# A change to a kernel

A Trainium2 kernel in Tile. Each change is traced through the code before it is run; then its result is given, and at the end why.

## The reference

~~~python
import math
import jax, jax.numpy as jnp
from jax import lax
import numpy as np
D_MODEL = 1024
BATCH = 1
SEQ = 512
DEPTH = 1
DEC_BATCH = 1
DEC_SEQ = 1024
PAST_LEN = 128
HEAD_DIM = 64
N_Q_HEADS = 8
N_KV_HEADS = 2
GROUP = N_Q_HEADS // N_KV_HEADS
ATTN_W = N_Q_HEADS * HEAD_DIM
KV_W = N_KV_HEADS * HEAD_DIM
POOL_WINDOWS = (2, 4, 8, 16)
POOL_CH = 128
POOL_W = POOL_CH * len(POOL_WINDOWS)
MIX_W = ATTN_W + POOL_W
IN_W = ATTN_W + 2 * KV_W + POOL_W
D_FF = 4 * D_MODEL
PLE_DIM = 256
GRID_W = 64
ROPE_THETA = 10000.0
ROPE_PAIRS = HEAD_DIM // 4
Q_BLOCK = 128
EPS = 1e-6
kernel_name = "hybrid_gqa_pool_encoder"
def _rmsnorm(x, g):
    xf = x.astype(jnp.float32)
    y = xf * lax.rsqrt(jnp.mean(xf * xf, axis=-1, keepdims=True) + EPS)
    return (y * g.astype(jnp.float32)).astype(x.dtype)
def _grid_angles(T):
    rows = T // GRID_W
    row = jnp.repeat(jnp.arange(rows, dtype=jnp.float32), GRID_W)
    col = jnp.tile(jnp.arange(GRID_W, dtype=jnp.float32), rows)
    inv_freq = ROPE_THETA ** (-jnp.arange(ROPE_PAIRS, dtype=jnp.float32) / ROPE_PAIRS)
    return row[:, None] * inv_freq[None, :], col[:, None] * inv_freq[None, :]
def _rope_half(x, ang):
    x1, x2 = x[..., :ROPE_PAIRS], x[..., ROPE_PAIRS:]
    c = jnp.cos(ang)[None, :, None, :]
    s = jnp.sin(ang)[None, :, None, :]
    return jnp.concatenate([x1 * c - x2 * s, x2 * c + x1 * s], axis=-1)
def _axial_rope(x, ang_row, ang_col):
    xf = x.astype(jnp.float32)
    half = HEAD_DIM // 2
    y = jnp.concatenate([_rope_half(xf[..., :half], ang_row),
                         _rope_half(xf[..., half:], ang_col)], axis=-1)
    return y.astype(x.dtype)
def _attention(q, k, v, q_g, k_g):
    B, T = q.shape[0], q.shape[1]
    ang_row, ang_col = _grid_angles(T)
    q = _axial_rope(_rmsnorm(q, q_g), ang_row, ang_col)
    k = _axial_rope(_rmsnorm(k, k_g), ang_row, ang_col)
    scale = 1.0 / math.sqrt(HEAD_DIM)
    nb = T // Q_BLOCK
    qb = q.reshape(B, nb, Q_BLOCK, N_KV_HEADS, GROUP, HEAD_DIM).transpose(1, 0, 2, 3, 4, 5)
    def block(qi):
        s = jnp.einsum('bqkgd,bskd->bkgqs', qi, k).astype(jnp.float32) * scale
        p = jax.nn.softmax(s, axis=-1).astype(v.dtype)
        return jnp.einsum('bkgqs,bskd->bqkgd', p, v)
    o = lax.map(block, qb)
    return o.transpose(1, 0, 2, 3, 4, 5).reshape(B, T, ATTN_W)
def _pool_mixer(u, w_pool, pool_scale):
    B, T, C = u.shape
    uf = u.astype(jnp.float32)
    cs = jnp.concatenate([jnp.zeros((B, 1, C), jnp.float32), jnp.cumsum(uf, axis=1)], axis=1)
    t = jnp.arange(T)
    outs = []
    for g, w in enumerate(POOL_WINDOWS):
        half = w // 2
        lo = jnp.clip(t - half, 0, T)
        hi = jnp.clip(t + half, 0, T)
        csg = cs[:, :, g * POOL_CH:(g + 1) * POOL_CH]
        win_sum = jnp.take(csg, hi, axis=1) - jnp.take(csg, lo, axis=1)
        mean = win_sum / (hi - lo).astype(jnp.float32)[None, :, None]
        outs.append(mean - uf[:, :, g * POOL_CH:(g + 1) * POOL_CH])
    d = jnp.stack(outs, axis=2).astype(u.dtype)
    y = jnp.einsum('btgc,gcd->btgd', d, w_pool).reshape(B, T, C)
    return y * pool_scale
def _layer(h, p_i, norm_mix_g, w_in, q_norm_g, k_norm_g, w_pool, pool_scale, w_out,
           norm_mlp_g, w_up, w_down, norm_ple_g, w_ple_gate, w_ple_proj):
    B, T, _ = h.shape
    a = _rmsnorm(h, norm_mix_g)
    z = a @ w_in
    q = z[..., :ATTN_W].reshape(B, T, N_Q_HEADS, HEAD_DIM)
    k = z[..., ATTN_W:ATTN_W + KV_W].reshape(B, T, N_KV_HEADS, HEAD_DIM)
    v = z[..., ATTN_W + KV_W:ATTN_W + 2 * KV_W].reshape(B, T, N_KV_HEADS, HEAD_DIM)
    u = z[..., ATTN_W + 2 * KV_W:]
    o_attn = _attention(q, k, v, q_norm_g, k_norm_g)
    o_pool = _pool_mixer(u, w_pool, pool_scale)
    h = h + jnp.concatenate([o_attn, o_pool], axis=-1) @ w_out
    m = _rmsnorm(h, norm_mlp_g)
    h = h + jnp.square(jax.nn.relu(m @ w_up)) @ w_down
    gate = jax.nn.sigmoid((_rmsnorm(h, norm_ple_g) @ w_ple_gate).astype(jnp.float32)).astype(h.dtype)
    h = h + gate * (p_i @ w_ple_proj)
    return h
def _trunk(x, p, norm_mix_g, w_in, q_norm_g, k_norm_g, w_pool, pool_scale, w_out,
           norm_mlp_g, w_up, w_down, norm_ple_g, w_ple_gate, w_ple_proj, final_norm_g):
    h = x
    for i in range(DEPTH):
        h = _layer(h, p[i], norm_mix_g[i], w_in[i], q_norm_g[i], k_norm_g[i], w_pool[i],
                   pool_scale[i], w_out[i], norm_mlp_g[i], w_up[i], w_down[i],
                   norm_ple_g[i], w_ple_gate[i], w_ple_proj[i])
    return _rmsnorm(h, final_norm_g)
def setup_inputs(seed: int = 0) -> dict:
    key = jax.random.key(seed)
    ks = jax.random.split(key, 20)
    f32 = jnp.float32
    def nrm(k, shape, scale):
        return jax.random.normal(k, shape, f32) * scale
    def gain(k, shape):
        return 1.0 + 0.05 * jax.random.normal(k, shape, f32)
    return {
        "x_prompt": nrm(ks[0], (BATCH, SEQ, D_MODEL), 1.0),
        "x_sample": nrm(ks[1], (DEC_BATCH, DEC_SEQ, D_MODEL), 1.0),
        "p_prompt": nrm(ks[2], (DEPTH, BATCH, SEQ, PLE_DIM), 1.0),
        "p_sample": nrm(ks[3], (DEPTH, DEC_BATCH, DEC_SEQ, PLE_DIM), 1.0),
        "norm_mix_g": gain(ks[4], (DEPTH, D_MODEL)),
        "w_in": nrm(ks[5], (DEPTH, D_MODEL, IN_W), D_MODEL ** -0.5),
        "q_norm_g": gain(ks[6], (DEPTH, HEAD_DIM)),
        "k_norm_g": gain(ks[7], (DEPTH, HEAD_DIM)),
        "w_pool": nrm(ks[8], (DEPTH, len(POOL_WINDOWS), POOL_CH, POOL_CH), POOL_CH ** -0.5),
        "pool_scale": gain(ks[9], (DEPTH, POOL_W)),
        "w_out": nrm(ks[10], (DEPTH, MIX_W, D_MODEL), MIX_W ** -0.5),
        "norm_mlp_g": gain(ks[11], (DEPTH, D_MODEL)),
        "w_up": nrm(ks[12], (DEPTH, D_MODEL, D_FF), D_MODEL ** -0.5),
        "w_down": nrm(ks[13], (DEPTH, D_FF, D_MODEL), D_FF ** -0.5),
        "norm_ple_g": gain(ks[14], (DEPTH, D_MODEL)),
        "w_ple_gate": nrm(ks[15], (DEPTH, D_MODEL, D_MODEL), D_MODEL ** -0.5),
        "w_ple_proj": nrm(ks[16], (DEPTH, PLE_DIM, D_MODEL), PLE_DIM ** -0.5),
        "final_norm_g": gain(ks[17], (D_MODEL,)),
    }
def reference(x_prompt, x_sample, p_prompt, p_sample, norm_mix_g, w_in, q_norm_g, k_norm_g,
              w_pool, pool_scale, w_out, norm_mlp_g, w_up, w_down, norm_ple_g, w_ple_gate,
              w_ple_proj, final_norm_g):
    y_prompt = _trunk(x_prompt, p_prompt, norm_mix_g, w_in, q_norm_g, k_norm_g, w_pool, pool_scale,
                      w_out, norm_mlp_g, w_up, w_down, norm_ple_g, w_ple_gate, w_ple_proj, final_norm_g)
    y_sample = _trunk(x_sample, p_sample, norm_mix_g, w_in, q_norm_g, k_norm_g, w_pool, pool_scale,
                      w_out, norm_mlp_g, w_up, w_down, norm_ple_g, w_ple_gate, w_ple_proj, final_norm_g)
    return (y_prompt, y_sample)
_drawn_inputs = setup_inputs
def setup_inputs(seed=0):
    import zlib
    import numpy as np
    out = dict(_drawn_inputs(seed))
    spreads = {}
    factors = {'q_norm_g': 8.0, 'k_norm_g': 8.0, 'norm_ple_g': 24.969}
    for name, (base, spread) in spreads.items():
        noise = np.random.default_rng([zlib.crc32(name.encode()), seed]).standard_normal(out[name].shape)
        drawn = base * np.exp(spread * noise) if base else spread * noise
        out[name] = __import__('jax').numpy.asarray(drawn.astype(out[name].dtype))
    for name, factor in factors.items():
        out[name] = (out[name] * factor).astype(out[name].dtype)
    return out
~~~

## The kernel

This version passes the check below. Parts that the changes do not touch are left out, as marked.

~~~python
import math
from collections import deque
from contextlib import ExitStack
import concourse.bass as bass
import concourse.tile as tile
from concourse import mybir
from concourse._compat import with_exitstack
F32 = mybir.dt.float32
F32R = mybir.dt.float32r
AF = mybir.ActivationFunctionType
ALU = mybir.AluOpType
AX = mybir.AxisListType
PSUM = bass.MemoryType.PSUM
DRAM = bass.MemoryType.DRAM
NOSYNC = mybir.DependencyInfo(mybir.DependencyClass.NoSync, mybir.DependencyReason.DATA)
P = 128
D = 1024
KD = D // P
EPS = 1e-6
NQ, NKV, HD = 8, 2, 64
NH = NQ + NKV
# ... lines 22 to 25 left out
NF = 32
CH = 512
# ... lines 28 to 30 left out
def encoder_layer(ctx, tc, xT, xn, xr, pT, w1, w2, w_pool, w_out, w_up, w_down, w_gate, w_proj,
# ... lines 32 to 34 left out
    ve, sc, gp, sy = nc.vector, nc.scalar, nc.gpsimd, nc.sync
# ... lines 36 to 42 left out
    def load(dst, src):
        ins = sy.dma_start(dst, src).ins
        if last_pe[0] is not None:
            tc.add_manual_dep(ins, last_pe[0].name, NOSYNC, reason="not before its turn")
    def as32(ap):
        return ap.bitcast(F32)
    def flat(ap):
        return as32(ap).rearrange("p a b -> p (a b)" if len(ap.shape) == 3 else "p a b c -> p (a b c)")
    const = ctx.enter_context(tc.tile_pool(name="const", bufs=1))
    small = ctx.enter_context(tc.tile_pool(name="small", bufs=4))
    slots = ctx.enter_context(tc.tile_pool(name="slots", bufs=NSLOT))
    dram = ctx.enter_context(tc.tile_pool(name="dram", bufs=1, space=DRAM))
# ... lines 55 to 57 left out
    def slot(shape, dt, name):
        n = math.prod(shape[1:])
        full = slots.tile([P, SLOT], dt, tag="s", name=name)
        v = full[:, 0:n]
        if len(shape) == 3:
            v = v.rearrange("p (a b) -> p a b", a=shape[1])
        elif len(shape) == 4:
            v = v.rearrange("p (a b c) -> p a b c", a=shape[1], b=shape[2])
        return v
    def tp_ps(name):
        return pst.tile([P, CH], F32, tag="tp", name=name)
    def psum_tags(side="left", **tags):
        pool = tc.alloc_tile_pool(name="ps_" + "_".join(tags), bufs=1, space=PSUM, side=side, reuse_waits="tile")
        def get(tag, name):
            return pool.tile([P, tags[tag][0] * CH], F32, tag=tag, name=name, bufs=tags[tag][1])
# ... lines 73 to 80 left out
    def three(a, b):
        return ((a[0], b[0]), (a[0], b[1]), (a[1], b[0]))
# ... lines 83 to 86 left out
    def load_x(t, parts=(slice(0, KD),)):
        raw = slot([P, KD, P], F32, f"xt{t}")
# ... lines 89 to 91 left out
    def split_x(t, raw, part=slice(0, KD)):
        if part.start == 0:
            xt[t] = [slot([P, KD, P], F32R, f"x{t}_{i}") for i in range(2)]
        hi, lo = (x[:, part] for x in xt[t])
# ... lines 96 to 103 left out
        sc.activation(nat, nat, AF.Square, scale=1.0 / math.sqrt(D), accum_out=ss)
# ... lines 105 to 108 left out
    def load_w(k):
        raw = slot([P, D], F32, f"w1r{k}")
# ... lines 111 to 158 left out
    gple_sb = const.tile([P, KD], F32, name="gple_sb")
    load(gple_sb, g_ple)
    gmlp_sb = const.tile([P, KD], F32, name="gmlp_sb")
# ... lines 162 to 166 left out
    gp.tensor_scalar(ones_sb, as32(ones_sb), 1.0, 1.0, op0=ALU.mult, op1=ALU.mult)
# ... lines 168 to 174 left out
    for nm, g in (("q", q_g), ("k", k_g)):
# ... lines 176 to 190 left out
    def mm_k(t, k):
# ... lines 192 to 194 left out
        hi = [(i, j, 0) for j in range(3) for i in range(2)] if k == 0 and t < 2 else [(i, j, 0) for i in range(2) for j in range(3)]
        lo = [(0, j, 1) for j in range(3)]
        for i, j, w_ in (hi[:3] + lo + hi[3:] if k else hi + lo):
# ... lines 198 to 231 left out
        ve.tensor_tensor(a, qz, qz, op=ALU.mult)
        hs = small.tile([P, NH], F32, tag="hs", name=f"hs{t}", bufs=2)
        ve.tensor_reduce(hs, a, axis=AX.X, op=ALU.add)
# ... lines 235 to 237 left out
        for _ in rotary_steps(t):
# ... lines 239 to 241 left out
        ve.tensor_tensor(qz, qz, hr.unsqueeze(2).to_broadcast([P, NH, HD]), op=ALU.mult)
# ... lines 243 to 271 left out
    def turn_qk(t):
        c, b = t // 4, t % 4
        _, qd, kd, _ = ev.pop(t)
# ... lines 275 to 283 left out
        for e, (h, _) in enumerate(swap):
# ... lines 285 to 288 left out
        ve.tensor_tensor(kl, kpv, as32(kh), op=ALU.subtract)
# ... lines 290 to 294 left out
    def pool_window(c, g):
# ... lines 296 to 300 left out
        lo, hi, h = 1, W_, 1
        e.tensor_tensor(cur[:, lo:hi], src[:, lo - 1:hi - 1], src[:, lo:hi], op=ALU.add)
        yield
        while 2 * h < w:
            lo, hi = lo + h, hi - h
# ... lines 306 to 308 left out
        for at, x, here in ((PAD, 0, c != 2), (PAD + CH - h, PAD, c != 1)):
# ... lines 310 to 330 left out
        py = tp_ps(f"py{c}{g}")
        for i, (w_, d_) in enumerate(three([w[:, g, :] for w in wp], [dhl[:, 0], dhl[:, 1]])):
# ... lines 333 to 341 left out
    fill = deque()
    WO = {}
    hT = {}
# ... lines 345 to 348 left out
        raw, WO[k] = WO[k], [slot([P, D], F32R, f"wo{k}_{i}") for i in range(2)]
        sc.copy(WO[k][0], raw)
        e.tensor_tensor(WO[k][1], raw, as32(WO[k][0]), op=ALU.subtract)
    class Unit:
        def __init__(self, s, t, g):
# ... lines 354 to 357 left out
            self.sums = small.tile([P, 4, 2], F32, tag="sums", name=f"sums{self.id}", bufs=3)
# ... lines 359 to 361 left out
        def score(self, j, tag="s"):
            hq, nch = self.g * 4 + j, self.nc
            S = ps(tag, f"S{self.id}{j}") if tag == "s" else tp_ps(f"S{self.id}{j}")
# ... lines 365 to 368 left out
            nm = small.tile([P, 1], F32, tag="nm", name=f"nm{self.id}{j}")
            ve.tensor_reduce(nm, S[:, :nch * CH], axis=AX.X, op=ALU.max, negate=True)
            self.S[j] = S, nm
        def soften(self, j):
            S, nm = self.S.pop(j)
# ... lines 374 to 394 left out
        def split(self, kt):
            tp, self.pt[kt] = self.pt[kt], slot([P, 2, CH], F32R, f"pt{self.id}{kt}")
            sc.copy(self.pt[kt][:, 0], tp)
            ve.tensor_tensor(self.pt[kt][:, 1], tp, as32(self.pt[kt][:, 0]), op=ALU.subtract)
        def weigh(self, kt):
            if kt == 0:
                self.o = acc_ps("acc", f"o{self.id}")
            last = kt == self.n - 1
            v, pt = vs[self.t0 // 4 + kt // 4][:, kt % 4, self.g, :], self.pt.pop(kt)
# ... lines 404 to 406 left out
        def finish(self):
            g, o = self.g, self.o
            ob = slot([P, D], F32, f"ob{self.id}")
            oc = ob[:, 512:768].rearrange("p (i t) -> p i t", i=2)
            sc.copy(ob[0:HD, 0:512], o[HD:P])
# ... lines 412 to 414 left out
            if self.s == 0:
                en = gp
                o2 = slot([P, CH], F32, f"oc{self.id}")
                sc.copy(o2[0:HD], o[0:HD])
                ov = o2.rearrange("p (i e t) -> p i e t", i=2, e=2)
            for e in range(2):
                en.tensor_tensor(oc[e * HD:(e + 1) * HD], ov[0:HD, :, e, :], obv[0:HD, :, e, :], op=ALU.add)
            self.oc = oc
        def join(self):
            g, oc, (p, b) = self.g, self.oc, divmod(self.t, 2)
            if p not in cat:
                cat[p] = [slot([P, 4, 2 * P], F32R, f"cat{p}_{i}") for i in range(2)]
            ch, cl = (x[:, 2 * g:2 * g + 2, b * P:(b + 1) * P] for x in cat[p])
            sc.copy(ch, oc)
            gp.tensor_tensor(cl, oc, as32(ch), op=ALU.subtract)
            if g == NKV - 1 and b == 1:
                ready.extend(heads_out(p))
    prompt, busy, ending = [True], [True], [False]
    cat, yb, ready = {}, {}, []
    chores = deque()
    def wait(n):
        for _ in range(n):
            yield
    def step(n=1):
        while n and chores:
            try:
                next(chores[0])
                n -= 1
            except StopIteration:
                chores.popleft()
    def rsqrt_rows(parts, w, name):
        n = w // P
        ss = tp_ps(f"ss{name}")
        for b in range(n):
            for i, part in enumerate(parts):
                pe.matmul(ss[:, b:b + 1], part[:, b * P:(b + 1) * P], as32(ones_sb[:, 0:1]),
                          start=i == 0, stop=i == len(parts) - 1)
        r = small.tile([P, 4], F32, tag="rs", name=f"rs{name}", bufs=2)
# ... lines 453 to 463 stand in the diff
        gp.tensor_scalar(rh[:, 0, :n], r[:, :n], 1.0, 1.0, op0=ALU.mult, op1=ALU.mult)
        gp.tensor_tensor(rh[:, 1, :n], r[:, :n], as32(rh[:, 0, :n]), op=ALU.subtract)
        dg = slot([P, 2, w], F32R, f"dg{name}")
        for i in range(2):
# ... lines 468 to 473 stand in the diff
    bcs = {}
    w_d = [dram.tile([P, CH], F32, name=f"w_d{c}") for c in range(3)]
    def lagged(pairs):
        late = None
        for first, second in pairs:
            first()
            if late:
                late()
            late = second
            yield
        late()
    def halves():
        return [slice(0, 1), slice(1, 2)] if busy[0] else [slice(0, 2)]
    def squares(c, nm, out, e):
        acc = slot([P, 2, CH], F32, f"sq{nm}{c}")
        hs = halves()
        for h in hs:
            sc.activation(acc[:, h], hT[c][0][:, h], AF.Square)
        yield
        def pairs():
            for a in range(1, 4):
                sq = slot([P, 2, CH], F32, f"sq{nm}{c}{a}")
                for h in hs:
                    yield (lambda a=a, h=h, sq=sq: sc.activation(sq[:, h], hT[c][a][:, h], AF.Square),
                           lambda h=h, sq=sq: e.tensor_tensor(acc[:, h], acc[:, h], sq[:, h], op=ALU.add))
# ... lines 499 to 540 stand in the diff
        acc = out[0]
        yield from wait(1)
        sh = slot([P, 2, CH], F32R, f"sh{c}")
        sc.copy(sh[:, 0], acc[:, 0])
        gp.tensor_tensor(sh[:, 1], acc[:, 0], as32(sh[:, 0]), op=ALU.subtract)
        yield from wait(3)
        bc = tp_ps(f"w{c}")
        for i in range(2):
            pe.matmul(bc, ones_sb, sh[:, i], start=i == 0, stop=i == 1)
        ve.tensor_scalar(acc[:, 0], bc, 1.0 / D, EPS, op0=ALU.mult, op1=ALU.add)
        sy.dma_start(w_d[c], acc[:, 0])
        yield
    def load_ms(c):
        ws[c] = slot([P, CH], F32, f"w{c}")
        load(ws[c], w_d[c])
    def raise_h(c, e=ve):
        for a in range(4):
            e.tensor_tensor(hT[c][a], hT[c][a], ws[c].unsqueeze(1).to_broadcast([P, 2, CH]), op=ALU.mult)
            yield
    def invert(c):
        for b in range(4):
# ... lines 562 to 567 stand in the diff
            yield
    def stat_g(c, e):
# ... lines 570 to 582 stand in the diff
            load(flat(yb[c][g]), yT_d[c][g])
    h_d = {c: [dram.tile([P, 2, CH], F32, name=f"h_d{c}_{a}") for a in range(4)] for c in range(3)}
    away = set()
    def spill(c):
        for a in range(4):
            sy.dma_start(h_d[c][a], hT[c][a])
        away.add(c)
        yield
    def load_h(c, a, src=None):
        hT.setdefault(c, {})[a] = slot([P, 2, CH], F32, f"h{c}{a}")
        load(hT[c][a], xr[c, a] if src is None else src)
        if src is not None:
            away.discard(c)
    def pool_out(c):
        st = {}
        def piece(d, q):
            def go():
                h = hT[c][d // 2][:, d % 2]
                if q == 0:
                    st[d] = (ps if prompt[0] else acc_ps)("pp" if prompt[0] else "acc", f"pp{c}{d}")
                    if d % 2 == 0 and d < KD - 2:
                        load_h(c, d // 2 + 1)
                for g in (2 * q, 2 * q + 1):
                    ws = [w[:, d * P:(d + 1) * P] for w in WO[4 + g]]
                    for i, (w_, y_) in enumerate(three(ws, [yb[c][g][:, 0], yb[c][g][:, 1]])):
                        pe.matmul(st[d], w_, y_, start=g == 0 and i == 0, stop=g == 3 and i == 2)
                if q == 1:
                    ve.tensor_tensor(h, st[d], h, op=ALU.add)
                    if c == 2 and d % 2:
                        sy.dma_start(h_d[c][d // 2], hT[c][d // 2])
                        away.add(c)
            return go
        return [piece(d, q) for d in range(KD) for q in range(2)]
    def heads_out(p):
        c, sl = p // 2, slice(p % 2 * 2 * P, (p % 2 + 1) * 2 * P)
        def piece(d):
            def go():
                assert c not in away
                h = hT[c][d // 2][:, d % 2, sl]
                po = (ps("pp", f"po{p}{d}") if prompt[0] else ps("s", f"po{p}{d}") if ending[0] and (p == 4 or d % 2)
                      else acc_ps("acc", f"po{p}{d}"))[:, 0:2 * P]
                for k in range(4):
                    ws = [w[:, d * P:(d + 1) * P] for w in WO[k]]
                    for i, (w_, x_) in enumerate(three(ws, [x[:, k, :] for x in cat[p]])):
                        pe.matmul(po, w_, x_, start=k == 0 and i == 0, stop=k == 3 and i == 2)
# ... lines 628 to 633 stand in the diff
        def __init__(self, c, g):
            self.c, self.g, self.id = c, g, f"{c}_{g}"
            self.w = {}
        def load_up(self):
            self.raw = [slot([P, D], F32, f"wur{self.id}{i}") for i in range(2)]
            for i in range(2):
                load(self.raw[i], w_up[2 * self.g + i])
        def load_down(self):
            self.dr = [slot([P, D], F32, f"wdr{self.id}{i}") for i in range(2)]
            for i in range(2):
                load(self.dr[i], w_down[(2 * self.g + i) * P:(2 * self.g + i + 1) * P, :])
        def feed(self):
            def split(i, x):
                t = self.w[i] = slot([P, 2, CH], F32R, f"w{self.id}_{i}")
                sc.copy(t[:, 0], x)
                gp.tensor_tensor(t[:, 1], x, as32(t[:, 0]), op=ALU.subtract)
            (a11, a12), (a21, a22) = ((r[:, 0:CH], r[:, CH:D]) for r in self.raw)
            s = [slot([P, 2, CH], F32, f"ws{self.id}{i}") for i in range(2)]
            s1, s2, s3, s4 = s[0][:, 0], s[0][:, 1], s[1][:, 0], s[1][:, 1]
            split(1, a11)
            ve.tensor_tensor(s1, a21, a22, op=ALU.add)
            yield
            ve.tensor_tensor(s2, s1, a11, op=ALU.subtract)
# ... lines 657 to 661 left out
            ve.tensor_tensor(s3, a11, a21, op=ALU.subtract)
            yield
            split(7, s3)
            ve.tensor_tensor(s4, a12, s2, op=ALU.subtract)
            yield
            split(3, s4)
            yield
            split(4, a22)
            yield
        def split_down(self):
            self.wd = [[slot([P, D], F32R, f"wd{self.id}{i}{j}") for j in range(2)] for i in range(2)]
            for i in range(2):
                for h in (slice(0, CH), slice(CH, D)):
                    hi, lo = (x[:, h] for x in self.wd[i])
                    sc.copy(hi, self.dr[i][:, h])
# ... lines 677 to 683 stand in the diff
                    pe.matmul(out, w_, m_, start=fresh and k == 0 and j == 0, stop=k == 3 and j == 2,
                              skip_group_check=not fresh)
        def down(self, a):
            pd = ps("d", f"pd{self.id}{a}")
            for e in range(2):
                d = 2 * a + e
                for f in range(2):
                    ws_ = [w[:, d * P:(d + 1) * P] for w in self.wd[f]]
                    for i, (w_, x_) in enumerate(three(ws_, [self.r[f][:, 0], self.r[f][:, 1]])):
                        pe.matmul(pd[:, e * CH:(e + 1) * CH], w_, x_, start=f == 0 and i == 0, stop=f == 1 and i == 2)
            h = hT[self.c][a]
            ve.tensor_tensor(h, pd.rearrange("p (a b) -> p a b", a=2), h, op=ALU.add)
        def run(self, between, after):
            A, B = slice(0, HF), slice(HF, CH)
            u = slot([P, 4, HF], F32, f"u{self.id}")
# ... lines 699 to 702 left out
            def bank(tag, nm):
                return (tp_ps(f"{nm}{self.id}") if tag == "tp" else ps(tag, f"{nm}{self.id}"))[:, 0:HF]
            x = bank("tp", "px")
            self.product(1, x)
            sc.copy(t, x)
# ... lines 708 to 711 left out
            ve.tensor_tensor(u2, y, t, op=ALU.add)
            after(6)
            self.product(2, x, False)
            sc.activation(c1[:, A], x, AF.Relu)
# ... lines 716 to 719 left out
            ve.tensor_tensor(u4, z, u2, op=ALU.add)
# ... lines 721 to 723 left out
            ve.tensor_tensor(c2[:, B], q, u4, op=ALU.add)
# ... lines 725 to 727 left out
            ve.tensor_tensor(c1[:, B], z, u2, op=ALU.add)
            sc.activation(c1[:, B], c1[:, B], AF.Relu)
            sc.activation(self.r[0][:, 0], c1, AF.Square)
            sc.activation(c1, c1, AF.Square)
            after(3)
            self.product(4, q, False)
            ve.tensor_tensor(c2[:, A], q, u2, op=ALU.add)
            sc.activation(c2, c2, AF.Relu)
            sc.activation(self.r[1][:, 0], c2, AF.Square)
            sc.activation(c2, c2, AF.Square)
# ... lines 738 to 741 left out
    NG = NF // 2
    pairs = [Pair(c, g) for c in range(3) for g in range(NG)]
# ... lines 744 to 749 left out
    feeding = stream()
    unit = Unit(0, 0, 0)
    first = {(10, 6): [lambda: load_q(0)],
# ... lines 753 to 773 left out
    gp.tensor_tensor(wp[1], wpr, as32(wp[0]), op=ALU.subtract)
    nxt = load_x(3), load_xn(3)
    rotary(0)
    for t in range(2, NT):
        if t % 4 == 0:
            start_chunk(t // 4)
        for k in range(KD):
# ... lines 781 to 797 left out
            if k == 2 and t in (4, 9):
                windows.extend(pool_window(t // 9, g) for g in range(4))
            clock[0] += 1
            if k == 4 and products and products[0][0] <= clock[0] - 6:
                pool_product(*products.pop(0)[1:])
            if k > 1 or t > 5:
                pool_step()
            for go in first.get((t, k), ()):
                go()
        evac(t, 0 if t < 4 else 1)
    if products:
        pool_product(*products.pop(0)[1:])
    ps_free()
    acc_ps, acc_free = psum_tags("right", acc=(1, 2))
    ps, ps_free = psum_tags(s=(1, 2), pp=(1, 2))
# ... lines 813 to 818 left out
    for i in range(5):
        extras[6 + i] = lambda: next(last_rotary, None)
    extras[8] = also(lambda: turn_qk(NT - 2), extras[8])
    pools = [pool_out(c) for c in range(3)]
    for c in range(2):
        pools[c][11] = also(pools[c][11], lambda c=c: load_pool(c + 1), lambda c=c: load_h(c + 1, 0))
    def wo_in(k):
        if k:
            split_wo(k - 1, (ve, gp)[k % 2])
# ... lines 828 to 831 left out
    fill.extend(pools[0] + pools[1] + pools[2] + [lambda: wo_in(4)])
    windows.extend(pool_window(2, g) for g in range(4))
    turning, lag, done = [], [], []
    cur, last = unit, (unit, 1)
    fill.popleft()()
    for at in range(2, 4 * len(units) + 6):
        idx, j = divmod(at, 4)
        if j == 0:
            cur = Unit(*units[idx]) if idx < len(units) else None
            if cur and cur.g == 0 and cur.t + 1 < NT:
                load_q(cur.t + 1)
        ending[0] = at > 4 * len(units)
        if at == first_sample:
            prompt[0] = False
            ps_free()
            ps, ps_free = psum_tags(s=(2, 2))
# ... lines 848 to 857 stand in the diff
        if last:
            last[0].soften(last[1])
        fresh = turning.pop(0) if turning else []
        if cur:
            cur.score(j)
        if last:
            last[0].norm(last[1])
            if last[1] == 3:
                n = last[0].n
                turning += [[(last[0], kt) for kt in range(i * n // 4, (i + 1) * n // 4)] for i in range(4)]
        filled = bool(fill) and at >= 3
# ... lines 869 to 878 left out
        n = 0 if at < 3 else 2 - at % 2 if at < first_sample else 1
        took = n and bool(fill)
        for _ in range(n):
            if fill and (len(fill) > 10 or at < 84 or at >= 4 * len(units)):
                fill.popleft()()
        fill.extend(ready)
        ready.clear()
        lag = fresh
        last = (cur, j) if cur else None
        if at in extras:
            extras[at]()
        if at > 3:
            clock[0] += 1
            if products and products[0][0] < clock[0]:
                pool_product(*products.pop(0)[1:])
            pool_step()
            if at < first_sample:
                pool_step()
            if took or at < 84 and at % 2:
                step()
    for un_ in done:
        un_.finish()
        un_.join()
    fill.extend(ready)
    busy[0] = False
    def steps_of(*acts):
# ... lines 905 to 933 stand in the diff
    def split_p(k):
        raw, WP[k] = WP[k], [slot([P, D], F32R, f"wpj{k}_{i}") for i in range(2)]
        sc.copy(WP[k][0], raw)
        gp.tensor_tensor(WP[k][1], raw, as32(WP[k][0]), op=ALU.subtract)
# ... lines 938 to 983 stand in the diff
            if before:
                before.down(i)
            if i == 1 and n + 1 < len(pairs):
                pairs[n + 1].load_down()
# ... lines 988 to 1017 stand in the diff
    ps, ps_free = psum_tags(g=(1, 6))
    def gate(c, o, w, d, sq):
        cols, tok = slice(d * P, (d + 1) * P), slice(o, o + w)
        a, e = divmod(d, 2)
        pj = ps("g", f"pj{c}{o}{d}")[:, :w]
        for k in range(2):
            ws = [x[:, cols] for x in WP[k]]
            for i, (w_, x_) in enumerate(three(ws, [x[:, k, tok] for x in gin[c, "p"]])):
                pe.matmul(pj, w_, x_, start=k == 0 and i == 0, stop=k == 1 and i == 2)
# ... lines 1027 to 1044 stand in the diff
        sc.activation(s, s, AF.Sigmoid)
        ve.tensor_tensor(s, pj, s, op=ALU.mult)
        ve.tensor_tensor(h, h, s, op=ALU.add)
        sc.activation(s, h, AF.Square)
        if o:
            sc.activation(h, h, AF.Copy, scale=gfin_sb[:, d:d + 1])
        if d == 0 or o and d == KD - 1:
            sq.append(s)
        else:
            gp.tensor_tensor(sq[0], sq[0], s, op=ALU.add)
    def finish(c, o, w, sq):
        tok = slice(o, o + w)
        if not o:
            yield from wait((3, 2, 3)[c])
        bc = yield from rsqrt_rows(sq, w, f"f{c}{o}")
        if o:
            for a, part in ((0, slice(0, 1)), (0, slice(1, 2)), (1, slice(0, 2)), (2, slice(0, 2)), (3, slice(0, 2))):
                h = hT[c][a][:, part, tok]
                ve.tensor_tensor(h, h, bc.unsqueeze(1).to_broadcast([P, part.stop - part.start, w]), op=ALU.mult)
                sy.dma_start(y_out[c, a][:, part, tok], h)
            return
        r = slot([P, w], F32, f"fr{c}{o}")
        sc.copy(r, bc)
        for a in range(4):
            for e in range(2):
                h = hT[c][a][:, e, tok]
# ... lines 1071 to 1092 stand in the diff
    ps_free()
_OUTS = [((3, 4, P, 2, CH), "float32")]
def _unlayout(y):
    y = y.transpose(0, 4, 1, 3, 2).reshape(1, NT * P, D)
    return y[:, :512], y[:, 512:]
def _layout(inputs):
    import numpy as np
    f = {k: np.asarray(v) for k, v in inputs.items()}
    x = np.concatenate([f["x_prompt"][0], f["x_sample"][0]], 0)
    p = np.concatenate([f["p_prompt"][0, 0], f["p_sample"][0, 0]], 0)
# ... lines 1103 to 1106 left out
    cols = np.concatenate([h_ * HD + perm for h_ in range(NH)] + [np.arange(NH * HD, 1280)])
    w = w[:, cols].reshape(KD, P, 1280)
# ... lines 1109 to 1117 left out
    for g, win in enumerate(WINDOWS):
        half = win // 2
        for i in range(half):
            edge[g, i] = np.float32(win) / np.float32(i + half)
            edge[g, PAD + i] = np.float32(win) / np.float32(win - i)
    edge = np.broadcast_to(edge, (P, 4, 2 * PAD))
    return {
# ... lines 1125 to 1129 left out
        "w_up": f["w_up"][0].reshape(KD, P, NF, P).transpose(2, 1, 0, 3).reshape(NF, P, D),
        "w_down": f["w_down"][0], "w_gate": f["w_ple_gate"][0], "w_proj": f["w_ple_proj"][0],
        "g_mix": f["norm_mix_g"][0].reshape(KD, P).T, "g_ple": f["norm_ple_g"][0].reshape(KD, P).T,
        "g_mlp": f["norm_mlp_g"][0].reshape(KD, P).T, "g_fin": f["final_norm_g"].reshape(KD, P).T,
        "q_g": rows(f["q_norm_g"][0][perm]), "k_g": rows(f["k_norm_g"][0][perm]),
        "p_scale": f["pool_scale"][0].reshape(4, P).T,
        "cs": cs, "edge": edge, "ident": np.eye(P, dtype=np.float32),
    }
def kernel(**inputs):
# ... lines 1139 to 1141 left out
    from concourse import mybir as _mybir
    from concourse.bass_utils import run_bass_kernel_spmd as _run
    nc = _bacc.Bacc("TRN2", target_bir_lowering=False, num_devices=1)
    arrays, args = {}, []
    for name, a in _layout(inputs).items():
        a = _np.ascontiguousarray(a)
        arrays[f"in_{name}_dram"] = a
        args.append(nc.dram_tensor(f"in_{name}_dram", a.shape, _mybir.dt.from_np(a.dtype), kind="ExternalInput").ap())
    for i, (shape, dtype) in enumerate(_OUTS):
        dt = _mybir.dt.from_np(_np.dtype(dtype))
        args.append(nc.dram_tensor(f"out_{i}_dram", shape, dt, kind="ExternalOutput").ap())
# ... lines 1153 to 1156 left out
~~~

## The check

Each version is built for the chip and then run in the instruction-level simulator with its race detector on. The run must end, and the outputs must be finite and agree with the reference within bounds. A version can fail by a data race, a semaphore race, a deadlock, NaN or inf, wrong values, a read of memory that it has not written, or a refusal by the build. The simulator fills memory that was never written with NaN and refuses most reads of bytes that still belong to an earlier tile. Tile gives a tile its slot at its first write; tiles of one tag take their slots in the order in which the code first writes them, while other ready work may be reordered; a deadlock over slots is found when the kernel is built.

## Change 1, to the kernel above

~~~diff
--- before.py
+++ after.py
@@ -453,11 +453,11 @@
         ve.tensor_scalar(r[:, :n], ss[:, :n], 1.0 / D, EPS, op0=ALU.mult, op1=ALU.add)
         gp.tensor_tensor(r[:, :n], r[:, :n], mhalf[:, :n], op=ALU.pow)
         spread = [P, n, P]
-        bc = tp_ps(f"bc{name}")
         if len(parts) > 1:
             dg = slot([P, w], F32, f"dg{name}")
             ve.tensor_tensor(dg.rearrange("p (a b) -> p a b", a=n), id_sb.unsqueeze(1).to_broadcast(spread),
                              r[:, :n].unsqueeze(2).to_broadcast(spread), op=ALU.mult)
+            bc = tp_ps(f"bc{name}")
             pe.matmul(bc[:, :w], as32(ones_sb), dg, start=True, stop=True)
             return bc[:, :w]
         rh = small.tile([P, 2, 4], F32R, tag="rh", name=f"rh{name}", bufs=2)
@@ -468,6 +468,7 @@
             ve.tensor_tensor(dg[:, i].rearrange("p (a b) -> p a b", a=n), id_sb.unsqueeze(1).to_broadcast(spread),
                              as32(rh[:, i, :n]).unsqueeze(2).to_broadcast(spread), op=ALU.mult)
         yield from wait(6 if name == "f20" else 3)
+        bc = tp_ps(f"bc{name}")
         for i in range(2):
             pe.matmul(bc[:, :w], ones_sb, dg[:, i], start=i == 0, stop=i == 1)
         return bc[:, :w]
@@ -499,42 +500,37 @@
         yield from lagged(pairs())
         e.tensor_tensor(acc[:, 0], acc[:, 0], acc[:, 1], op=ALU.add)
         out.append(acc)
-    def load_m(c):
-        mraw[c] = [slot([P, 2, CH], F32, f"m{c}_{a}") for a in range(4)]
-        for a in range(4):
-            load(mraw[c][a], h_d[c][a])
-    def operands(c):
-        m = mraw.pop(c)
+    def make_m(c, et, el):
         A, B = slice(0, HF), slice(HF, CH)
-        MO[c], T, steps = {}, {}, {i: [] for i in range(8)}
-        def quarter(half, tok):
-            return [m[2 * half + b][:, :, tok] for b in range(2)]
-        def scale(a, h):
-            sc.activation(m[a][:, h], m[a][:, h], AF.Copy, scale=gmlp_sb[:, 2 * a + h:2 * a + h + 1])
-        def minus(nm, x, y, b):
-            if nm not in T:
-                t = slot([P, 4, HF], F32, f"t{nm}{c}")
-                T[nm] = [t[:, 0:2], t[:, 2:4]]
-            ve.tensor_tensor(T[nm][b], x()[b], y()[b], op=ALU.subtract)
-        def high(i, x, b):
-            if i not in MO[c]:
-                MO[c][i] = [slot([P, 4, HF], F32R, f"mo{c}_{i}{j}") for j in range(2)]
-            sc.copy(MO[c][i][0][:, 2 * b:2 * b + 2], x()[b])
-        def low_(i, x, b):
-            hi, lo = (t[:, 2 * b:2 * b + 2] for t in MO[c][i])
-            (gp, ve)[b].tensor_tensor(lo, x()[b], as32(hi), op=ALU.subtract)
-        steps[0] = [lambda a=a, h=h: scale(a, h) for a in (0, 1, 2, 3) for h in range(2)]
-        b11, b12, b21, b22 = (lambda: quarter(0, A)), (lambda: quarter(0, B)), (lambda: quarter(1, A)), (lambda: quarter(1, B))
-        t = [lambda i=i: T[i] for i in range(5)]
-        sums = {6: ((1, b12, b11), (2, b22, t[1])), 7: ((3, b22, b12),), 4: ((4, b21, t[2]),)}
-        for i, x in ((1, b11), (6, t[2]), (2, b21), (5, t[1]), (7, t[3]), (3, b22), (4, t[4])):
-            for nm, p, q in sums.get(i, ()):
-                steps[i] += [lambda nm=nm, p=p, q=q, b=b: minus(nm, p, q, b) for b in range(2)]
-            for b in range(2):
-                steps[i] += [lambda i=i, x=x, b=b: high(i, x, b)]
-            for b in range(2):
-                steps[i] += [lambda i=i, x=x, b=b: low_(i, x, b)]
-        return steps
+        for b in range(2):
+            m = [slot([P, 2, CH], F32, f"m{c}_{2 * i + b}") for i in range(2)]
+            for i in range(2):
+                load(m[i], h_d[c][2 * i + b])
+            yield
+            for i in range(2):
+                for h in range(2):
+                    k = 2 * (2 * i + b) + h
+                    sc.activation(m[i][:, h], m[i][:, h], AF.Copy, scale=gmlp_sb[:, k:k + 1])
+                yield
+            tt = [slot([P, 2, 2, HF], F32, f"t{c}_{b}{i}") for i in range(2)]
+            t1, t2, t3, t4 = (tt[i // 2][:, i % 2] for i in range(4))
+            b11, b12, b21, b22 = m[0][:, :, A], m[0][:, :, B], m[1][:, :, A], m[1][:, :, B]
+            for o, x, y in ((t1, b12, b11), (t2, b22, t1), (t3, b22, b12), (t4, b21, t2)):
+                et.tensor_tensor(o, x, y, op=ALU.subtract)
+                yield
+            def pairs():
+                for i, x in ((1, b11), (6, t2), (2, b21), (5, t1), (7, t3), (3, b22), (4, t4)):
+                    out = slot([P, 2, 2, HF], F32R, f"mm{c}_{i}{b}")
+                    def low_part(i=i, x=x, out=out):
+                        el.tensor_tensor(out[:, 1], x, as32(out[:, 0]), op=ALU.subtract)
+                        for j in range(2):
+                            sy.dma_start(mo_d[c][i][j][:, 2 * b:2 * b + 2], as32(out[:, j]))
+                    yield (lambda x=x, out=out: sc.copy(out[:, 0], x)), low_part
+            yield from lagged(pairs())
+    def load_mo(c, i):
+        MO[c, i] = [slot([P, 4, HF], F32R, f"mo{c}_{i}{j}") for j in range(2)]
+        for j in range(2):
+            load(as32(MO[c, i][j]), mo_d[c][i][j])
     def mean_square(c, e=ve):
         out = []
         yield from squares(c, "m", out, e)
@@ -562,6 +558,7 @@
             w = ws[c][:, b * P:(b + 1) * P]
             ve.reciprocal(w, w)
             yield
+        sy.dma_start(w_d[c], ws[c])
     def lower_h(c, e):
         for a in range(4):
             e.tensor_tensor(hT[c][a], hT[c][a], ws[c].unsqueeze(1).to_broadcast([P, 2, CH]), op=ALU.mult)
@@ -570,13 +567,16 @@
         out = []
         yield from squares(c, "g", out, e)
         yield from wait((3, 2, 3)[c])
-        acc = out[0]
-        bc = yield from rsqrt_rows([acc[:, 0]], CH, f"g{c}")
-        sc.copy(acc[:, 1], bc)
-        bcs[c] = acc[:, 1]
-        yield
-    mraw, MO, ws = {}, {}, {}
+        bc = yield from rsqrt_rows([out.pop()[:, 0]], CH, f"g{c}")
+        if c != 1:
+            bcs["t"] = slot([P, 2, CH], F32, f"bcs{c}")
+        sc.copy(bcs["t"][:, c % 2], bc)
+        bcs[c] = bcs["t"][:, c % 2]
+        yield
+    MO, ws = {}, {}
     HF = CH // 2
+    ORDER = (1, 6, 2, 5, 7, 3, 4)
+    mo_d = [{i: [dram.tile([P, 4, HF], F32, name=f"mo_d{c}_{i}{j}") for j in range(2)] for i in ORDER} for c in range(3)]
     def load_pool(c):
         yb[c] = [slot([P, 2, CH], F32R, f"yb{c}{g}") for g in range(4)]
         for g in range(4):
@@ -628,6 +628,8 @@
                 ve.tensor_tensor(h, po, h, op=ALU.add)
                 if d == KD - 1 and p % 2:
                     chores.extend((mean_square(c, gp), spill(c)))
+                    if c == 0:
+                        chores.append(make_m(0, gp, gp))
             return go
         return [piece(d) for d in range(KD)]
     class Pair:
@@ -677,7 +679,7 @@
                     (gp, ve)[i].tensor_tensor(lo, self.dr[i][:, h], as32(hi), op=ALU.subtract)
                     yield
         def product(self, i, out, fresh=True):
-            w, m = self.w.pop(i), MO[self.c][i]
+            w, m = self.w.pop(i), MO[self.c, i]
             for k in range(4):
                 ws_ = [w[:, j, k * P:(k + 1) * P] for j in range(2)]
                 for j, (w_, m_) in enumerate(three(ws_, [x[:, k, :] for x in m])):
@@ -848,10 +850,10 @@
         if at == 82:
             for a in range(4):
                 load_h(2, a, h_d[2][a])
-        if at == 96:
-            load_m(0)
-        if at == 97:
+        if at == 94:
             pairs[0].load_up()
+        if at >= 95 and at < 102:
+            load_mo(0, ORDER[at - 95])
         for un_ in done:
             un_.finish()
         joining = done
@@ -905,29 +907,28 @@
         for act in acts:
             act()
             yield
-    made = operands(0)
-    made = [act for i in (0, 1, 6, 2, 5, 7, 3, 4) for act in made[i]]
-    chores.append(steps_of(*[lambda i=i: [act() for act in made[i:i + 2]] for i in range(0, len(made), 2)]))
     while fill:
         fill.popleft()()
         step(2)
-    for _ in range(4):
-        next(feeding)
-        step(2)
-    while chores:
-        step()
+        if len(fill) % 2 == 0 and len(fill) < 8:
+            next(feeding)
     ps_free()
     acc_free()
     ps, ps_free = psum_tags(d=(2, 2), u=(1, 2))
     WG, WP, gin = {}, {}, {}
-    def load_g(k):
-        WG[k] = slot([P, D], F32, f"wgr{k}")
-        load(WG[k], w_gate[k * P:(k + 1) * P, :])
-    def split_g(k):
-        raw, WG[k] = WG[k], [slot([P, D], F32R, f"wg{k}_{i}") for i in range(2)]
-        g = gple_sb[:, k:k + 1]
-        sc.activation(WG[k][0], raw, AF.Copy, scale=g)
-        ve.scalar_tensor_tensor(WG[k][1], raw, g, as32(WG[k][0]), op0=ALU.mult, op1=ALU.subtract)
+    def load_g(q, j):
+        WG["r", q, j] = slot([P, 4, 2 * P], F32, f"wgr{q}{j}")
+        load(WG["r", q, j], w_gate[j * CH:(j + 1) * CH, q * 2 * P:(q + 1) * 2 * P].rearrange("(k p) d -> p k d", p=P))
+    def split_g(d, e):
+        if d not in WG:
+            WG[d] = [slot([P, KD, P], F32R, f"wg{d}_{i}") for i in range(2)]
+        for j in range(2):
+            raw = WG["r", d // 2, j][:, :, d % 2 * P:(d % 2 + 1) * P]
+            hi, lo = (x[:, 4 * j:4 * j + 4] for x in WG[d])
+            sc.copy(hi, raw)
+            yield
+            e.tensor_tensor(lo, raw, as32(hi), op=ALU.subtract)
+            yield
     def load_p(k):
         WP[k] = slot([P, D], F32, f"wpr{k}")
         load(WP[k], w_proj[k * P:(k + 1) * P, :])
@@ -938,46 +939,66 @@
     def load_pp(c):
         gin[c, "r"] = slot([P, 2, CH], F32, f"pr{c}")
         load(gin[c, "r"], pT[c])
-    def gate_in(c, e, n=4):
-        if (c, "r") in gin:
-            raw = gin.pop((c, "r"))
-            gin[c, "h"] = []
-            pp = gin[c, "p"] = [slot([P, 2, CH], F32R, f"pp{c}_{i}") for i in range(2)]
-            sc.copy(pp[0], raw)
-            e.tensor_tensor(pp[1], raw, as32(pp[0]), op=ALU.subtract)
-            yield
-        hl = gin[c, "h"]
-        for a in range(len(hl), len(hl) + n):
-            hl.append([slot([P, 2, CH], F32R, f"hg{c}{a}_{i}") for i in range(2)])
-            sc.copy(hl[a][0], hT[c][a])
-            e.tensor_tensor(hl[a][1], hT[c][a], as32(hl[a][0]), op=ALU.subtract)
-            yield
+    def split_pp(c, e):
+        raw = gin.pop((c, "r"))
+        pp = gin[c, "p"] = [slot([P, 2, CH], F32R, f"pp{c}_{i}") for i in range(2)]
+        sc.copy(pp[0], raw)
+        e.tensor_tensor(pp[1], raw, as32(pp[0]), op=ALU.subtract)
+    def gate_in(c, a):
+        hl = [slot([P, 2, CH], F32R, f"hg{c}{a}_{i}") for i in range(2)]
+        for h in range(2):
+            g = gple_sb[:, 2 * a + h:2 * a + h + 1]
+            sc.activation(hl[0][:, h], hT[c][a][:, h], AF.Copy, scale=g)
+            ve.scalar_tensor_tensor(hl[1][:, h], hT[c][a][:, h], g, as32(hl[0][:, h]), op0=ALU.mult, op1=ALU.subtract)
+        gin[c, a] = hl
     def store_h(c):
         for a in range(4):
             sy.dma_start(hl_d[c][a], hT[c][a])
         yield
     hl_d = [[dram.tile([P, 2, CH], F32, name=f"hl_d{c}_{a}") for a in range(4)] for c in range(2)]
-    last_pair = pairs[-1]
+    def put_in(c):
+        for a in range(4):
+            gate_in(c, a)
+            for i in range(2):
+                sy.dma_start(hg_d[a][i], flat(gin[c, a][i]))
+            del gin[c, a]
+            yield
+    hg_d = [[dram.tile([P, D], F32, name=f"hg_d{a}{i}") for i in range(2)] for a in range(4)]
+    def load_in(c, a):
+        gin[c, a] = [slot([P, 2, CH], F32R, f"hg{c}{a}_{i}") for i in range(2)]
+        for i in range(2):
+            load(flat(gin[c, a][i]), hg_d[a][i])
+    def first_weights():
+        for j in range(2):
+            load_g(0, j)
+        load_p(0), load_p(1), load_pp(0)
+        yield
+        for d in range(2):
+            yield from split_g(d, (gp, ve)[d])
+        split_p(0)
+        yield
+        split_p(1)
+        yield
+        split_pp(0, ve)
     before = None
     for n, pair in enumerate(pairs):
         c, g = pair.c, pair.g
-        made = {}
+        raising = None
         if g == 0:
             for a in range(4):
                 load_h(c, a, h_d[c][a])
             load_ms(c)
-            chores.append(raise_h(c))
-        if g == 1 and c:
-            load_ms(c - 1)
-        if g == NG - 1 and c < 2:
-            made = operands(c + 1)
-        if g == NG - 2 and c < 2:
-            load_m(c + 1)
-        if pair is last_pair:
-            load_p(0), load_p(1), load_g(0)
-            for a in range(4):
-                load_h(0, a, hl_d[0][a])
-        elif n == 0:
+            raising = raise_h(c)
+        if g == 1:
+            chores.append(invert(c))
+            if c:
+                load_ms(c - 1)
+                chores.extend((lower_h(c - 1, ve), stat_g(c - 1, ve), store_h(c - 1)))
+            if c == 1:
+                chores.append(put_in(0))
+            if c < 2:
+                chores.append(make_m(c + 1, ve, gp))
+        if n == 0:
             pair.load_down()
         splits = pair.split_down()
         def between(i):
@@ -988,30 +1009,27 @@
         def after(i):
             next(feeding, None)
             next(splits, None)
-            if i == 1:
-                for act in made.get(0, ()):
-                    act()
-            for act in made.get(i, ()):
-                act()
+            if raising and i != 6:
+                next(raising, None)
+            if g == NG - 1 and c < 2:
+                load_mo(c + 1, i)
+            if n == len(pairs) - 1:
+                if i == 1:
+                    chores.append(first_weights())
+                if i in (5, 7, 3, 4):
+                    load_in(0, (5, 7, 3, 4).index(i))
             step()
         pair.run(between, after)
         for _ in splits:
             pass
-        if g == 0:
-            while chores:
-                step()
-        if g == 1 and c:
-            chores.extend((invert(c - 1), lower_h(c - 1, ve), stat_g(c - 1, ve), store_h(c - 1)))
+        for _ in raising or ():
+            pass
         before = pair
-    chores.append(steps_of(lambda: split_p(0), lambda: split_p(1), lambda: split_g(0)))
-    for k in range(1, KD):
-        load_g(k)
-    load_pp(0)
-    late = gate_in(0, gp)
-    chores.append(steps_of(*[lambda: next(late) for _ in range(5)], *[lambda k=k: split_g(k) for k in range(1, KD)]))
+    for a in range(4):
+        load_h(0, a, hl_d[0][a])
     for a in range(4):
         before.down(a)
-        step(4)
+        step(2)
     while chores:
         step()
     ps_free()
@@ -1027,18 +1045,24 @@
         step()
         pg = ps("g", f"pg{c}{o}{d}")[:, :w]
         hooks = () if c == 1 and d == KD - 1 or c == 2 and o == 0 else (2, 5) if c == 1 else (3,)
+        if c == 0 and d % 2 == 0 and d < KD - 2:
+            for j in range(2):
+                load_g(d // 2 + 1, j)
+        splits = split_g(d + 2, (gp, ve)[d % 2]) if c == 0 and d < KD - 2 else iter(())
         for k in range(KD):
-            ws = [x[:, cols] for x in WG[k]]
-            for i, (w_, x_) in enumerate(three(ws, [x[:, k % 2, tok] for x in gin[c, "h"][k // 2]])):
+            ws = [x[:, k, :] for x in WG[d]]
+            for i, (w_, x_) in enumerate(three(ws, [x[:, k % 2, tok] for x in gin[c, k // 2]])):
                 pe.matmul(pg, w_, x_, start=k == 0 and i == 0, stop=k == KD - 1 and i == 2)
             if k in hooks:
                 step()
+            if k % 2 == 0:
+                next(splits, None)
+            elif c < 2 and d == KD - 1:
+                del gin[c, k // 2]
+                gate_in(c + 1, k // 2)
         if d == 0:
             while c not in bcs:
                 step()
-        if d == KD - 1 and c < 2 and o == 0:
-            for _ in coming.pop():
-                pass
         s = slot([P, w], F32, f"s{c}{o}{d}")
         h = hT[c][a][:, e, tok]
         ve.tensor_tensor(s, pg, bcs[c][:, tok], op=ALU.mult)
@@ -1071,22 +1095,21 @@
                 ve.scalar_tensor_tensor(h, h, gfin_sb[:, 2 * a + e:2 * a + e + 1], r, op0=ALU.mult, op1=ALU.mult)
             sy.dma_start(y_out[c, a][:, :, tok], hT[c][a][:, :, tok])
             yield
-    coming = []
     groups = ((0, 0, CH), (1, 0, CH), (2, 0, CH // 2), (2, CH // 2, CH // 2))
     for c, o, w in groups:
         sq = []
         for d in range(KD):
+            if c == 0 and d == 0:
+                load_ms(2)
+                chores.extend((lower_h(2, ve), stat_g(2, ve)))
             if d == 4 and c < 2:
                 load_pp(c + 1)
-                coming.append(gate_in(c + 1, ve))
+            if c == 0 and d == 4:
+                for a in range(4):
+                    load_h(1, a, hl_d[1][a])
+            if c < 2 and d == KD - 1:
+                split_pp(c + 1, ve)
             gate(c, o, w, d, sq)
-            if c == 1 and d in (5, 6):
-                next(coming[-1])
-        if c == 0:
-            load_ms(2)
-            for a in range(4):
-                load_h(1, a, hl_d[1][a])
-            chores.extend((invert(2), lower_h(2, ve), stat_g(2, ve)))
         chores.append(finish(c, o, w, sq))
     while chores:
         step()
~~~

### Trace

1. The hunks, in the diff's order.
   - `rsqrt_rows`: `tp_ps(f"bc{name}")` moves later, next to its matmuls, on tag "tp".
   - `load_m`/`operands` become `make_m(c, et, el)` and `load_mo(c, i)`. These use slots m, t, mm and mo, and new DRAM tiles `mo_d[c][i][j]`.
   - `invert` ends by writing `ws[c]` back to `w_d[c]`.
   - `stat_g` writes into the shared slot `bcs["t"]`.
   - `ORDER` and `mo_d` are declared.
   - `heads_out` queues `make_m(0, gp, gp)` on `chores`.
   - `product` indexes `MO[self.c, i]`.
   - Attention loop: `load_up` runs at 94 and `load_mo(0, ORDER[at - 95])` at 95 to 101.
   - The tail after the loop loses `operands(0)` and `while chores: step()`.
   - The gate weights, `gate_in`, `put_in`, `load_in`, `hg_d`, the pair loop and the gate loop are reorganised.

2. Does the later `bc` break `rsqrt_rows`? Both branches make it before their first matmul, and that matmul has `start=True` (`start=i == 0`). The writes cover `[:, :w]`, which is what is returned. Nothing reads it earlier, so the move is harmless.

3. Does `make_m` form the same operands? For half b, `m[i]` loads `h_d[c][2 * i + b]`, so `b11, b12` come from block b and `b21, b22` from block 2+b, as `quarter` gave. The differences t1=b12-b11, t2=b22-t1, t3=b22-b12 and t4=b21-t2 match `sums`. The gain column `k = 2 * (2 * i + b) + h` matches `2 * a + h`. Each slot [P,2,2,256] has 1024 elements. The DMA writes `mo_d[c][i][j][:, 2 * b:2 * b + 2]`, shape [P,2,256], from `as32(out[:, j])`. The values agree.

4. Is the operand placement legal? GpSimd as `et` or `el` touches only SBUF slots. The DMAs move between SBUF and DRAM, with both sides fp32 through `as32`, so there is no cast on the sync queue. No PSUM operand appears.

5. Who writes `mo_d[0][i][j]` before `load_mo(0, i)` reads it? The writes are inside the generator `make_m(0)`, so they exist only once `step()` has driven it far enough. A load traced earlier has no write to depend on. The two positions must be counted.

6. When does `make_m(0)` enter `chores`? It enters in `heads_out(1)`, at `d == KD - 1 and p % 2`, i.e. that batch's eighth piece. `fill` holds at least `pools[0] + pools[1] + pools[2] + [wo_in(4)]`, 3*16+1 = 49 pieces, and one is popped before the loop. There are 8 prompt units (4 tiles x 2 groups) and 16 sample units, so 24 in all and the loop runs at = 2 to 101. Unit 8, the first sample unit, scores at 32 and needs two-bank S, so `first_sample` is taken as 32.

7. Pops: `n = 2 - at % 2` for at 3 to 31 gives 15 odd trips of one and 14 even trips of two, 43. The remaining 5 go at 32 to 36. `heads_out(0)` and `heads_out(1)` were appended behind these, so they take 37 to 44 and 45 to 52. The last piece therefore runs at about at = 52 and queues `mean_square(0, gp)`, `spill(0)` and `make_m(0)`. A longer initial `fill` only makes this later.

8. How many steps precede at = 95? The printed rule is `if took or at < 84 and at % 2: step()`, one step per trip. Even if every trip from 52 to 83 stepped, that is 32. From 84 to 95 a pop needs `len(fill) > 10`. `heads_out(4)` supplies 8 pieces there, so `took` is false and nothing steps. With batches of 8 becoming ready near 54 and 70, a closer count is 52, 53, 55-62, four odd trips 63-69, 71-78 and three odd trips 79-83: about 25.

9. How many steps are needed?
   - `squares` with `busy[0]` true uses two halves: one yield, then 3*2 = 6 through `lagged`.
   - `mean_square` adds `wait(1)`, `wait(3)` and one yield: 12 in total.
   - `spill(0)` takes step 13. A StopIteration is not charged, since `n -= 1` follows `next`.
   - `make_m(0)` with b=0: load at step 14, scales 15-16, differences 17-20, copies 21-27.
   - With b=1: load at 28, scales 29-30, differences 31-34, first copy 35. `low_part` of operand 1 runs at step 36, and that call issues the DMA to `mo_d[0][1][j][:, 2:4]`.
   So 36 steps are needed before the load at 95, against an upper count of 32 and a likely 25.

10. What does the load then do? At 95, `load_mo(0, 1)` reads all of `mo_d[0][1][j]`, shape [P,4,256], while columns 2:4 have no write traced. At about 25 steps, b=0 has stored operands 1, 6, 2 and 5. The trips 96 to 101 add one step each, bringing the count to about 30 or 31, so no operand's b=1 half is stored before its load at 96 to 101 either. The later `make_m` writes become successors of those reads. Tile's ordering follows traced accesses, so it cannot pull a later write ahead.

11. Could another step fill the gap? Lines 869 to 878 are left out, as are parts of the set-up of `extras`; a `step()` there would change the count. Every printed step in the loop has been counted. The old tail's `while chores: step()` guaranteed completion before pair 0, and that guard is removed.

12. Does the same hazard recur for c = 1 and 2? `make_m(c + 1)` is queued at g == 1 and needs 28 steps, with its last store at the call after them; at c == 1 it stands behind `invert`, `lower_h`, `stat_g`, `store_h` and `put_in`. About 14 pairs with seven `after` calls each give some 98 steps before `load_mo` at g == 15. The order holds there.

13. Do those loads overwrite operands still in use? `load_mo(c + 1, i)` uses fresh slots after `after(i)`. The printed `after(6)` precedes `product(2, ...)` and `after(3)` precedes `product(4, ...)`, which fits an old pair freed after its last product. NSLOT is left out, so a slot total cannot be formed.

14. Is `w_d` right on reuse? `raise_h(c)` is drained in pair g=0 and `invert(c)` is queued at g=1. The write-back is traced long before `load_ms(c)` at the next chunk's g=1, or at the gate for c=2. `lower_h(c - 1)` follows all downs of c-1, which finish in the next g=0. This closes.

15. `bcs["t"]`: c=0 makes it and fills half 0, c=1 fills half 1, and c=2 makes a new slot. `bcs[0]` and `bcs[1]` keep views of the first. `hg_d` is written by `put_in(0)` during chunk 1 and read at the last pair. `gate_in(c + 1, a)` runs after the final matmul on `gin[c, a]`. Nothing fails here.

16. The deciding point is steps 8 to 10: the loads at 95 to 101 are traced before the second half of `mo_d[0]` is stored, on every schedule if the unseen lines hold no further steps. The first failure would be a read of DRAM never written, ahead of the NaN that it would spread. The remaining doubt is those unseen lines, and slot pressure that cannot be summed.

Verdict before the run: it reads memory that it has not written, or goes out of bounds (chance of passing: 30 in 100).

### Result

The version produced NaN or inf.

~~~text
NonfiniteError: mo_d0_10_262 has 65536 nan elements, 50%
~~~

## Trying a fix

Steps 8 to 10 found it. `mo_d0_10` is `mo_d[0][1][0]`; its 65536 NaNs are 128*2*256 elements, the unstored `b` = 1 half of 128*4*256. A repair must trace both halves before trip 95; an end-of-trip drain at 93 guarantees that without counting steps.

~~~diff
--- before.py
+++ after.py
@@ -899,4 +899,7 @@
             if took or at < 84 and at % 2:
                 step()
+            if at == 93:
+                while chores:
+                    step()
     for un_ in done:
         un_.finish()
~~~

`make_m(0)` joins `chores` near trip 52, so draining at 93 stores all 14 tiles of `mo_d[0]` before their loads. It runs where `step` already runs. At most six slots for m, t and mm are live in it, before `load_up` and the fourteen mo slots, so the slot peak should not rise. Remaining risks are tag "tp" pressure, `mean_square(2)` landing at another place of the pair loop, and a fault in the gate phase that the NaN hid. Chance of passing: 77 in 100.

The patched version passed the check.

The run confirms that storing both halves before trip 95 is enough; the patched version was not run on a chip. The patch cures the fault. "A repair must trace both halves before trip 95" is too strict: each operand's halves must be stored before its own load, and the loads could be moved later instead. The patch gives up spreading the queued steps over later trips, and also drains chores that the loads do not need. "guarantees that" holds only if `make_m(0)` is queued by trip 93; "near trip 52" rests on left-out lines. The `load_mo(c + 1, i)` in the last pair of chunks 0 and 1 (`g == NG - 1 and c < 2`) still relies on a count of steps.

## Why change 1 failed

The rule is the code's own order of writer and reader: Tile orders only traced accesses, so a store traced after a load cannot move ahead of it. Before the change there was no `mo_d`; the operands stayed in SBUF, and `while chores: step()` finished them before the pairs. On a chip the load would take stale DRAM bytes into pair 0's products, so the result is harmed too.

The trace in hindsight. The cause was right (steps 5, 9 and 10 on the missing half). Step 16, "a read of DRAM never written, ahead of the NaN", misplaced the report: the check stopped on NaN.

Step 8, "`took` is false and nothing steps", is false. `took = n and bool(fill)` ignores the `len(fill) > 10` test, so held pieces still allow a step. With `heads_out(4)` ready near 85, about 34 steps precede trip 95, not 25; this is still below 36. The "upper count of 32" in step 9 falls with it: trips 52 to 94 allow 43, so the count alone did not prove the fault, and step 16's "on every schedule" was not shown. Step 10's "about 30 or 31" becomes about 40. Step 11's "Every printed step in the loop has been counted" is false for the same reason.

Steps 6 to 8 rested on left-out lines; the 50% settles that 22 to 35 steps had run before the load. The patched version ran through the code of steps 12 to 15 and passed, with its chores advanced earlier than in the version traced.

To carry over. When a generator advanced by a step counter writes a DRAM tile, and a load at a fixed trip reads it, count the yields up to the last store against the steps taken. Read the step condition literally, and prefer finishing the generator before the load, or a load issued by the code that made the last store.
